# Splitting the first group's layer-norm statistics between VectorE and ScalarE, with reordered start-up work and filler matmuls

A Trainium2 kernel in raw Bass, reviewed for correctness before it was run.

## The reference

~~~python
import math
import jax, jax.numpy as jnp
from jax import lax
import numpy as np
D_MODEL = 1024
BATCH = 1
SEQ = 512
DEPTH = 1
DEC_BATCH = 1
DEC_SEQ = 2048
PAST_LEN = 128
MIX_WIDTH = D_MODEL
FOURIER_WIDTH = D_MODEL // 2
N_FOURIER_GROUPS = 4
FOURIER_GROUP = FOURIER_WIDTH // N_FOURIER_GROUPS
HEAD_DIM = 64
N_HEADS = (MIX_WIDTH - FOURIER_WIDTH) // HEAD_DIM
N_KV_HEADS = 2
Q_PER_KV = N_HEADS // N_KV_HEADS
ATTN_WIDTH = N_HEADS * HEAD_DIM
KV_WIDTH = N_KV_HEADS * HEAD_DIM
IN_WIDTH = FOURIER_WIDTH + ATTN_WIDTH + 2 * KV_WIDTH
WINDOW = 128
BLOCK = 128
D_FF = 4 * D_MODEL
LN_EPS = 1e-5
DEEPNORM_ALPHA = (2.0 * DEPTH) ** 0.25
DEEPNORM_BETA = (8.0 * DEPTH) ** -0.25
NEG_BIG = -1e30
kernel_name = 'hymba_fnet_swa_alibi_deepnorm_encoder'
def layer_norm(x, g, b):
    xf = x.astype(jnp.float32)
    mu = jnp.mean(xf, axis=-1, keepdims=True)
    var = jnp.mean(jnp.square(xf - mu), axis=-1, keepdims=True)
    y = (xf - mu) * lax.rsqrt(var + LN_EPS) * g.astype(jnp.float32) + b.astype(jnp.float32)
    return y.astype(x.dtype)
def alibi_slopes():
    h = jnp.arange(N_HEADS, dtype=jnp.float32)
    return jnp.exp2(-8.0 * (h + 1.0) / N_HEADS)
def fourier_mix(u, w_fourier):
    B, S, _ = u.shape
    ug = u.reshape(B, S, N_FOURIER_GROUPS, FOURIER_GROUP).astype(jnp.float32)
    f = jnp.real(jnp.fft.fft2(ug, axes=(1, 3), norm='ortho')).astype(u.dtype)
    out = jnp.einsum('bsgc,gcd->bsgd', f, w_fourier)
    return out.reshape(B, S, FOURIER_WIDTH)
def windowed_attention(q, k, v, sink_logits):
    B, S, _ = q.shape
    nb = S // BLOCK
    qb = q.reshape(B, nb, BLOCK, N_KV_HEADS, Q_PER_KV, HEAD_DIM)
    def band(t):
        t = t.reshape(B, S, N_KV_HEADS, HEAD_DIM)
        tp = jnp.pad(t, ((0, 0), (WINDOW, WINDOW), (0, 0), (0, 0)))
        tp = tp.reshape(B, nb + 2, BLOCK, N_KV_HEADS, HEAD_DIM)
        return jnp.concatenate([tp[:, :-2], tp[:, 1:-1], tp[:, 2:]], axis=2)
    kb = band(k)
    vb = band(v)
    scale = 1.0 / math.sqrt(HEAD_DIM)
    scores = jnp.einsum('bnqkgd,bnskd->bnkgqs', qb, kb,
                        preferred_element_type=jnp.float32) * scale
    qi = jnp.arange(BLOCK)
    si = jnp.arange(3 * BLOCK)
    rel = si[None, :] - WINDOW - qi[:, None]
    dist = jnp.abs(rel).astype(jnp.float32)
    key_pos = jnp.arange(nb)[:, None] * BLOCK + si[None, :] - WINDOW
    valid = (jnp.abs(rel) <= WINDOW)[None, :, :] & ((key_pos >= 0) & (key_pos < S))[:, None, :]
    slopes = alibi_slopes().reshape(N_KV_HEADS, Q_PER_KV)
    scores = scores - slopes[:, :, None, None] * dist
    scores = jnp.where(valid[None, :, None, None], scores, NEG_BIG)
    sink = sink_logits.astype(jnp.float32).reshape(N_KV_HEADS, Q_PER_KV)[None, None, :, :, None, None]
    m = jnp.maximum(jnp.max(scores, axis=-1, keepdims=True), sink)
    p = jnp.exp(scores - m)
    denom = jnp.sum(p, axis=-1, keepdims=True) + jnp.exp(sink - m)
    probs = (p / denom).astype(v.dtype)
    out = jnp.einsum('bnkgqs,bnskd->bnqkgd', probs, vb)
    return out.reshape(B, S, ATTN_WIDTH)
def encoder_layer(x, w_in, w_fourier, sink_logits, w_out, ln_mix_g, ln_mix_b,
                  w_ff1, w_ff2, ln_ffn_g, ln_ffn_b):
    proj = x @ w_in
    c1 = FOURIER_WIDTH
    c2 = c1 + ATTN_WIDTH
    c3 = c2 + KV_WIDTH
    u = proj[..., :c1]
    q = proj[..., c1:c2]
    k = proj[..., c2:c3]
    v = proj[..., c3:]
    heads = jnp.concatenate([fourier_mix(u, w_fourier),
                             windowed_attention(q, k, v, sink_logits)], axis=-1)
    x = layer_norm(DEEPNORM_ALPHA * x + heads @ w_out, ln_mix_g, ln_mix_b)
    h = jnp.square(jax.nn.relu(x @ w_ff1))
    x = layer_norm(DEEPNORM_ALPHA * x + h @ w_ff2, ln_ffn_g, ln_ffn_b)
    return x
def trunk(x, ln_emb_g, ln_emb_b, w_in, w_fourier, sink_logits, w_out, ln_mix_g, ln_mix_b,
          w_ff1, w_ff2, ln_ffn_g, ln_ffn_b):
    x = layer_norm(x, ln_emb_g, ln_emb_b)
    for l in range(DEPTH):
        x = encoder_layer(x, w_in[l], w_fourier[l], sink_logits[l], w_out[l],
                          ln_mix_g[l], ln_mix_b[l], w_ff1[l], w_ff2[l],
                          ln_ffn_g[l], ln_ffn_b[l])
    return x
def setup_inputs(seed: int = 0) -> dict:
    key = jax.random.key(seed)
    ks = jax.random.split(key, 16)
    f32 = jnp.float32
    nrm = lambda k, shape, s: jax.random.normal(k, shape, f32) * s
    return {
        'x_prompt': nrm(ks[0], (BATCH, SEQ, D_MODEL), 1.0),
        'x_sample': nrm(ks[1], (DEC_BATCH, DEC_SEQ, D_MODEL), 1.0),
        'ln_emb_g': 1.0 + nrm(ks[2], (D_MODEL,), 0.02),
        'ln_emb_b': nrm(ks[3], (D_MODEL,), 0.02),
        'w_in': nrm(ks[4], (DEPTH, D_MODEL, IN_WIDTH), D_MODEL ** -0.5),
        'w_fourier': nrm(ks[5], (DEPTH, N_FOURIER_GROUPS, FOURIER_GROUP, FOURIER_GROUP), FOURIER_GROUP ** -0.5),
        'sink_logits': nrm(ks[6], (DEPTH, N_HEADS), 0.5),
        'w_out': nrm(ks[7], (DEPTH, MIX_WIDTH, D_MODEL), DEEPNORM_BETA * MIX_WIDTH ** -0.5),
        'ln_mix_g': 1.0 + nrm(ks[8], (DEPTH, D_MODEL), 0.02),
        'ln_mix_b': nrm(ks[9], (DEPTH, D_MODEL), 0.02),
        'w_ff1': nrm(ks[10], (DEPTH, D_MODEL, D_FF), D_MODEL ** -0.5),
        'w_ff2': nrm(ks[11], (DEPTH, D_FF, D_MODEL), DEEPNORM_BETA * D_FF ** -0.5),
        'ln_ffn_g': 1.0 + nrm(ks[12], (DEPTH, D_MODEL), 0.02),
        'ln_ffn_b': nrm(ks[13], (DEPTH, D_MODEL), 0.02),
    }
def reference(x_prompt, x_sample, ln_emb_g, ln_emb_b, w_in, w_fourier, sink_logits, w_out,
              ln_mix_g, ln_mix_b, w_ff1, w_ff2, ln_ffn_g, ln_ffn_b):
    y_prompt = trunk(x_prompt, ln_emb_g, ln_emb_b, w_in, w_fourier, sink_logits, w_out,
                     ln_mix_g, ln_mix_b, w_ff1, w_ff2, ln_ffn_g, ln_ffn_b)
    y_sample = trunk(x_sample, ln_emb_g, ln_emb_b, w_in, w_fourier, sink_logits, w_out,
                     ln_mix_g, ln_mix_b, w_ff1, w_ff2, ln_ffn_g, ln_ffn_b)
    return (y_prompt, y_sample)
_drawn_inputs = setup_inputs
def setup_inputs(seed=0):
    import zlib
    import numpy as np
    out = dict(_drawn_inputs(seed))
    spreads = {}
    factors = {'ln_emb_b': 2.796,
     'sink_logits': 8.0,
     'ln_mix_g': 7.653,
     'ln_mix_b': 7.287,
     'ln_ffn_g': 8.284,
     'ln_ffn_b': 7.924}
    for name, (base, spread) in spreads.items():
        noise = np.random.default_rng([zlib.crc32(name.encode()), seed]).standard_normal(out[name].shape)
        drawn = base * np.exp(spread * noise) if base else spread * noise
        out[name] = __import__('jax').numpy.asarray(drawn.astype(out[name].dtype))
    for name, factor in factors.items():
        out[name] = (out[name] * factor).astype(out[name].dtype)
    return out
~~~

## The kernel before

This version passed the check below.

Parts that the change does not touch are left out, as marked.

~~~python
import itertools
import math
from contextlib import ExitStack
import numpy as np
import concourse.bass as bass
from concourse import mybir
F32 = mybir.dt.float32
F32R = mybir.dt.float32r
ACT = mybir.ActivationFunctionType
ALU = mybir.AluOpType
P = 128
D = 1024
KT = D // P
SEQS = ((0, 512), (512, 2048))
TOK = sum(s for _, s in SEQS)
GRP = 512
NG = TOK // GRP
TPG = GRP // P
NT = TOK // P
FOUR = 512
NFG = 4
FOURIER_HALF = P // 2
HD = 64
NH = 8
NKV = 2
QPK = NH // NKV
IN_W = FOUR + NH * HD + 2 * NKV * HD
KROW = NH * HD
VROW = KROW + NKV * HD
FROW = VROW + NKV * HD
UNITS = IN_W // P
FF = 4 * D
EPS = 1e-5
ALPHA = 2.0 ** 0.25
QSCALE = -1.0 / math.sqrt(HD)
BIG = 1e30
UP_GROUPS = ((0, 512), (1024, 384), (1792, 384))
UP_ORDER = (("P1", "A11", "B11"), ("P6", "S2", "T2"), ("P2", "A12", "B21"), ("P5", "S1", "T1"), ("P7", "S3", "T3"),
            ("P4", "A22", "T4"), ("P3", "S4", "B22"))
DOWN_ORDER = (("P1", "A11", "B11"), ("P6", "S2", "T2"), ("P2", "A12", "B21"), ("P7", "S3", "T3"), ("P5", "S1", "T1"),
              ("P4", "A22", "T4"), ("P3", "S4", "B22"))
H_ORDER = ("A11", "A12", "A22", "S1", "S2", "S3", "S4")
T_ORDER = ("T1", "T3", "T4", "T2")
X_SLOT = {b: j for j, (_, _, b) in enumerate(UP_ORDER)}
def first_pair(g):
    return sum(half // P for _, half in UP_GROUPS[:g])
def pair_of(q):
    g = max(g for g in range(len(UP_GROUPS)) if first_pair(g) <= q)
    return g, q - first_pair(g)
def split_mm(tensor, out, w_hi, w_lo, m_hi, m_lo, first, last, again=False):
    tensor.matmul(out, w_lo, m_hi, start=first, stop=False, skip_group_check=again)
    tensor.matmul(out, w_hi, m_lo, start=False, stop=False, skip_group_check=again)
    return tensor.matmul(out, w_hi, m_hi, start=False, stop=last, skip_group_check=again)
def keep_busy(tensor, out, a, b, n):
    for _ in range(n):
        tensor.matmul(out, a, b, start=True, stop=True)
class Phase:
    def __init__(self, nc, ctx, phase, held):
# ... lines 59 to 64 left out
    def sb(self, name, shape, dt=F32):
        return self.ctx.enter_context(self.nc.sbuf_tensor(f"{self.phase}_{name}", shape, dt))
    def ps(self, name, shape):
        return self.ctx.enter_context(self.nc.psum_tensor(f"{self.phase}_{name}", shape, F32))
    def sem(self, name):
        self.used.append(self.nc.alloc_semaphore(f"{self.phase}_{name}"))
# ... lines 71 to 73 left out
def embed_project(nc, held, x, ln_g, ln_b, w_in, ident, ident_d, xn_d, proj_d, w2_d, t_d, w1_d, ws_d, k_raw, place, load_mixing,
                  load_short_unit, load_sine_unit, load_table, stage_st, short_parts):
    FC = 3 * P
    REST = IN_W - FC
    with ExitStack() as ctx:
        al = Phase(nc, ctx, "a", held)
        x_nrm = place[:, 0:TPG * D].rearrange("p (j c) -> p j c", j=TPG)
        xg_own, gain, shift = (place[:, (TPG + i) * D:(TPG + i + 1) * D] for i in range(3))
        w_raw = place[:, (TPG + 3) * D:]
        w_hi = al.sb("w_hi", [P, KT, IN_W], F32R)
        w_lo = al.sb("w_lo", [P, KT, IN_W], F32R)
        shared = k_raw[:].rearrange("p v t -> p (v t)")
        x_in = shared[:, 0:TPG * D].rearrange("p (j c) -> p j c", j=TPG)
        xg = [xg_own, shared[:, TPG * D:(TPG + 1) * D]]
        xt_hi = al.sb("xt_hi", [P, KT, GRP], F32R)
        xt_lo = al.sb("xt_lo", [P, KT, GRP], F32R)
        stage = al.sb("stage", [P, 4, GRP])
        stats = al.sb("stats", [P, TPG, 2, 6])
        mv = al.sb("mv", [P, TPG, 2])
        var_eps = al.sb("var_eps", [P, TPG])
        rstd = al.sb("rstd", [P, TPG])
        mhalf = al.sb("mhalf", [P, TPG])
        eps = al.sb("eps", [P, TPG])
        bank = al.ps("bank", [P, 8, 512])
        gain_in, shift_in, ident_in, mhalf_set = al.sem("gain_in"), al.sem("shift_in"), al.sem("ident_in"), al.sem("mhalf_set")
        w_first = [w_raw[:, k * FC:(k + 1) * FC] for k in range(KT)]
        w_rest = [w_raw[:, at:at + REST] for at in (KT * FC, KT * FC + REST, 0, REST, 2 * REST)]
        WR = len(w_rest)
        w_first_ld, w_rest_ld = al.sems("w_first_ld", KT), al.sems("w_rest_ld", WR)
        w_hi_done, w_split = al.sem("w_hi_done"), al.sem("w_split")
        w_four_hi, w_folded, w_four_split = al.sem("w_four_hi"), al.sem("w_folded"), al.sem("w_four_split")
        x_first_ld = al.sems("x_first_ld", TPG)
        x_ld, x_free = al.sems("x_ld", TPG), al.sem("x_free")
        stats_done, var_done, rstd_done = al.sem("stats_done"), al.sem("var_done"), al.sem("rstd_done")
        xn_ready = al.sem("xn_ready")
        xn_st = al.sems("xn_st", TPG)
        turned, xt_hi_done, xt_done = al.sem("turned"), al.sem("xt_hi_done"), al.sem("xt_done")
        proj_done, stage_done = al.sem("proj_done"), al.sem("stage_done")
        quad_ld, quad_done, t_st = al.sems("quad_ld", 2), al.sem("quad_done"), al.sems("t_st", 2)
        quad = w_raw[:, 0:2 * 4 * 512].rearrange("p (s b c) -> p s b c", s=2, b=4)
        passed = al.sem("passed")
        first_tables, u_short, u_short_ld, u_sine, sine_folds, u_sine_ld, t_raw_ld, (half_fold, ends, bias) = short_parts
        tables_split, short_folded = al.sem("tables_split"), al.sem("short_folded")
        PLAIN = FROW - FC
        def order(first):
            sines = FROW // P + 2
            return list(range(UNITS)) if first else [sines, sines + 1, *range(FROW // P, sines), *range(FROW // P)]
        def folded(k):
            return xg[k // 2 % 2][:, k % 2 * FOUR:(k % 2 + 1) * FOUR]
        def uses(s):
            return len(range(s, UNITS, 4))
        block = al.block()
        @block.sync
        def _(sp):
            for j in range(TPG):
                sp.dma_start(x_in[:, j, :], x[j * P:(j + 1) * P, :]).then_inc(x_first_ld[j], 16)
                if j == 0:
                    sp.dma_start(gain, ln_g.partition_broadcast(P)).then_inc(gain_in, 16)
                    sp.dma_start(shift, ln_b.partition_broadcast(P)).then_inc(shift_in, 16)
            sp.dma_start(ident[:], ident_d).then_inc(ident_in, 16)
            for k in range(KT):
                sp.dma_start(w_first[k], w_in[k * P:(k + 1) * P, 0:FC]).then_inc(w_first_ld[k], 16)
# ... lines 136 to 157 left out
            def store_up(p):
                sp.wait_ge(quad_done, 4 * (NG - 1) + p + 1)
                to = ws_d[p * P:(p + 1) * P, :].rearrange("p (l h c) -> p l h c", l=2, h=2)
                for h in range(2):
                    sp.dma_start(to[:, :, 1 - h, :], quad[:, p, 2 * h:2 * h + 2, :]).then_inc(t_st[p], 16)
            def body(g, more, first=False):
                for j in range(TPG):
                    sp.wait_ge(xn_ready, g * TPG + j + 1)
                    sp.dma_start(xn_d[bass.ds(g * GRP + j * P, P), :], x_nrm[:, j, :]).then_inc(xn_st[j], 16)
                if more:
                    load_quad(g, 0)
# ... lines 169 to 203 left out
            sp.wait_ge(w_folded, KT)
            body(0, True, True)
            with sp.Fori(1, NG - 1) as g:
                body(g, True)
            body(NG - 1, False)
            for s in range(2):
                sp.wait_ge(t_st[s], 16 * (2 * (NG - 1) + 3))
            for j in range(TPG):
                sp.wait_ge(xn_st[j], 16 * (NG + 1))
        @block.gpsimd
        def _(pool):
            def load_x(g):
                for j in range(TPG):
                    pool.wait_ge(x_free, (g - 1) * TPG + j + 1)
                    pool.dma_start(x_in[:, j, :], x[bass.ds(g * GRP + j * P, P), :]).then_inc(x_ld[j], 16)
            def inverse_std_of(j):
                pool.wait_ge(stats_done, j + 1)
                pool.tensor_tensor(var_eps[:, j:j + 1], mv[:, j, 1:2], eps[:, j:j + 1], ALU.add).then_inc(var_done, 1)
                pool.wait_ge(var_done, j + 1)
                pool.tensor_tensor(rstd[:, j:j + 1], var_eps[:, j:j + 1], mhalf[:, j:j + 1], ALU.pow
                                   ).then_inc(rstd_done, 1)
            def inverse_std(g):
                pool.wait_ge(stats_done, g * TPG + TPG)
                pool.tensor_tensor(var_eps[:], mv[:, :, 1], eps[:], ALU.add).then_inc(var_done, 1)
                pool.wait_ge(var_done, g + TPG)
                pool.tensor_tensor(rstd[:], var_eps[:], mhalf[:], ALU.pow).then_inc(rstd_done, 1)
            pool.memset(mhalf[:], -0.5).then_inc(mhalf_set, 1)
            pool.memset(eps[:], EPS).then_inc(mhalf_set, 1)
            pool.wait_ge(mhalf_set, 2)
            for j in range(TPG):
                inverse_std_of(j)
            with pool.Fori(1, NG) as g:
                load_x(g)
                inverse_std(g)
        @block.vector
        def _(dve):
            def w_low_first(k):
                dve.wait_ge(w_hi_done, k + 1)
# ... lines 242 to 251 left out
            def w_low_four(k):
                dve.wait_ge(w_four_hi, k + 1)
                dve.tensor_tensor(w_lo[:, k, FROW:], folded(k), w_hi[:, k, FROW:].bitcast(F32), ALU.subtract
                                  ).then_inc(w_four_split, 1)
            def moments_of(j):
                dve.wait_ge(x_first_ld[j], 16)
                for h in range(2):
                    dve.bn_stats(stats[:, j, h, :], x_in[:, j, h * 512:(h + 1) * 512])
                dve.drain()
                dve.bn_aggr(mv[:, j, :], stats[:, j, :, :]).then_inc(stats_done, 1)
            def moments(g):
                for j in range(TPG):
                    dve.wait_ge(x_ld[j], g * 16)
                    for h in range(2):
                        dve.bn_stats(stats[:, j, h, :], x_in[:, j, h * 512:(h + 1) * 512])
                dve.drain()
                for j in range(TPG):
                    dve.bn_aggr(mv[:, j, :], stats[:, j, :, :]).then_inc(stats_done, 1)
                dve.drain()
            def normalise(g, j, first=False):
                if first and j == 0:
                    dve.wait_ge(gain_in, 16)
                dve.scalar_tensor_tensor(xg[j % 2], x_in[:, j, :], mv[:, j, 0:1], gain, ALU.subtract,
                                         ALU.mult).then_inc(x_free, 1)
                dve.drain()
                if first:
                    dve.wait_ge(rstd_done, j + 1)
                    if j == 0:
                        dve.wait_ge(shift_in, 16)
                dve.wait_ge(turned, g * KT + KT)
                dve.wait_ge(xn_st[j], g * 16 + 16)
                dve.scalar_tensor_tensor(x_nrm[:, j, :], xg[j % 2], rstd[:, j:j + 1], shift, ALU.mult,
                                         ALU.add).then_inc(xn_ready, 1)
            def sums(g, j):
                b = quad[:, j % 2, :, :]
                dve.wait_ge(quad_ld[j % 2], (2 * g + j // 2) * 16 - 16)
                dve.tensor_tensor(b[:, 0, :], b[:, 1, :], b[:, 0, :], ALU.subtract)
                dve.drain()
                dve.tensor_tensor(b[:, 1, :], b[:, 3, :], b[:, 1, :], ALU.subtract)
                dve.drain()
                dve.tensor_tensor(b[:, 3, :], b[:, 3, :], b[:, 0, :], ALU.subtract)
                dve.drain()
                dve.tensor_tensor(b[:, 2, :], b[:, 3, :], b[:, 2, :], ALU.subtract).then_inc(quad_done, 1)
            def xt_lows(g):
                for k in range(KT):
                    dve.wait_ge(xt_hi_done, g * KT + k + 1)
                    dve.tensor_tensor(xt_lo[:, k, :], bank[:, k, :], xt_hi[:, k, :].bitcast(F32),
                                      ALU.subtract).then_inc(xt_done, 1)
            def up_sums(p):
                b = quad[:, p, :, :]
                dve.wait_ge(quad_ld[p], 16 * (2 * (NG - 1) + 1))
                dve.tensor_tensor(b[:, 2, :], b[:, 3, :], b[:, 2, :], ALU.add)
                dve.drain()
                dve.tensor_tensor(b[:, 3, :], b[:, 0, :], b[:, 3, :], ALU.subtract)
                dve.drain()
                dve.tensor_tensor(b[:, 0, :], b[:, 2, :], b[:, 0, :], ALU.subtract)
                dve.drain()
                dve.tensor_tensor(b[:, 1, :], b[:, 1, :], b[:, 0, :], ALU.subtract).then_inc(quad_done, 1)
            for j in range(TPG):
                if j == TPG - 1:
                    for k in range(KT // 2):
                        w_low_first(k)
                moments_of(j)
                dve.drain()
                normalise(0, j, True)
            for k in range(KT // 2, KT):
                w_low_first(k)
            xt_lows(0)
            for k in range(KT):
                w_low_rest(k)
                fold_channels(k)
                if k:
                    w_low_four(k - 1)
            w_low_four(KT - 1)
            dve.drain()
            with dve.Fori(1, NG) as g:
                moments(g)
                dve.wait_ge(rstd_done, g + TPG)
                for j in range(TPG):
                    normalise(g, j)
                for j in (0, 1):
                    sums(g, j)
                xt_lows(g)
                for j in (2, 3):
                    sums(g, j)
            for p in range(2):
                up_sums(p)
            dve.wait_ge(turned, KT * (NG + 1))
            for j in range(TPG):
                dve.wait_ge(xn_st[j], 16 * (NG + 1))
            for i, (raw, hi, lo) in enumerate(first_tables):
                if i == 2:
                    for p in range(2):
# ... lines 345 to 348 left out
                dve.tensor_tensor(lo, raw, hi.bitcast(F32), ALU.subtract).then_inc(tables_split, 1)
                if i == 1:
                    dve.wait_ge(u_short_ld, 48)
                    fold_short(dve, u_short, half_fold, ends, bias).then_inc(short_folded, 1)
            dve.wait_ge(u_sine_ld, 64)
            fold_sine(dve, u_sine, half_fold, sine_folds)
        @block.scalar
        def _(act):
            for s in range(4):
                act.sem_inc(stage_st[s], 16)
            for j in range(TPG):
                act.sem_inc(xn_st[j], 16)
            for s in range(2):
                act.sem_inc(t_st[s], 16)
            act.sem_inc(stage_done, UNITS)
            for k in range(KT):
                act.wait_ge(w_first_ld[k], 16)
                act.copy(w_hi[:, k, 0:FC], w_first[k]).then_inc(w_hi_done, 1)
            def w_high_rest(k):
                act.wait_ge(w_rest_ld[k % WR], 16 * (k // WR + 1))
                act.copy(w_hi[:, k, FC:FROW], w_rest[k % WR][:, 0:PLAIN]).then_inc(w_hi_done, 1)
            def w_high_four(k):
                act.wait_ge(w_folded, k + 1)
                act.copy(w_hi[:, k, FROW:], folded(k)).then_inc(w_four_hi, 1)
            def body(g, first):
                early = 3 if first else KT
                if first:
                    for k in range(early):
                        w_high_rest(k)
                for k in range(KT):
                    act.wait_ge(turned, g * KT + KT + k + 1)
                    act.copy(xt_hi[:, k, :], bank[:, k, :]).then_inc(xt_hi_done, 1)
                if first:
                    for k in range(KT):
                        w_high_four(k)
                        if k + early < KT:
                            w_high_rest(k + early)
                for i, m in enumerate(order(first)):
                    act.wait_ge(proj_done, g * UNITS + i + 1)
                    act.wait_ge(stage_st[i % 4], g * (16 * uses(i % 4)) + (i // 4) * 16 + 16)
                    is_q = m < KROW // P
                    act.mul(stage[:, i % 4, :], bank[:, i % 8, :], QSCALE if is_q else 1.0
                            ).then_inc(stage_done, 1)
            body(0, True)
            with act.Fori(1, NG) as g:
                body(g, False)
        @block.tensor
        def _(pe):
            pe.sem_inc(turned, KT)
            pe.wait_ge(ident_in, 16)
            def body(g, first):
                if first:
                    for j in range(TPG):
                        pe.wait_ge(xn_ready, j + 1)
                        for k in range(KT):
                            mm = pe.transpose(bank[:, k, j * P:(j + 1) * P], x_nrm[:, j, k * P:(k + 1) * P],
                                              ident[:])
                            if j == TPG - 1:
                                mm.then_inc(turned, 1)
                else:
                    pe.wait_ge(xn_ready, g * TPG + TPG)
                    for k in range(KT):
                        pe.wait_ge(stage_done, g * UNITS + (k + 9 if k < UNITS - 8 else k + 1))
                        for j in range(TPG):
                            mm = pe.transpose(bank[:, k, j * P:(j + 1) * P], x_nrm[:, j, k * P:(k + 1) * P],
                                              ident[:])
                        mm.then_inc(turned, 1)
                for i, m in enumerate(order(first)):
                    out = bank[:, i % 8, :]
                    if i >= 8:
                        pe.wait_ge(stage_done, g * UNITS + UNITS + i - 7)
                    for k in range(KT):
                        if first and m in (0, FC // P):
                            pe.wait_ge(w_split, (KT if m else 0) + k + 1)
                        if first and m == FROW // P:
# ... lines 424 to 427 left out
                        mm = split_mm(pe, out, w_hi[:, k, cols], w_lo[:, k, cols], xt_hi[:, k, :],
                                      xt_lo[:, k, :], k == 0, k == KT - 1)
                    mm.then_inc(proj_done, 1)
            body(0, True)
            with pe.Fori(1, NG) as g:
                body(g, False)
def half_sums(u, n, op):
    q, half = n // 4, n // 2
    return [(u[..., 1:q + 1], u[..., n - 1:n - 1 - q:-1], op),
            (u[..., half - 1:half - 1 - q:-1], u[..., half + 1:half + 1 + q], op)]
def end_terms(dve, ends, bias, e, u, size):
    count = u.shape[1] if len(u.shape) == 3 else 1
    first, middle = (u[:, :, at] if len(u.shape) == 3 else u[:, at:at + 1] for at in (0, size // 2))
    dve.tensor_tensor(ends[:, e:e + count, 0], first, middle, ALU.add)
    dve.tensor_tensor(ends[:, e:e + count, 1], first, middle, ALU.subtract)
    dve.drain()
    dve.tensor_scalar(bias[:, e:e + count, :], ends[:, e:e + count, :], 1.0 / math.sqrt(size), None, ALU.mult)
def fold_short(dve, u_short, half_fold, ends, bias):
    size = SEQS[0][1]
    halves = half_fold.rearrange("p h (i s) -> p h i s", i=4)
    parts = ((slice(0, 2), ALU.subtract), (slice(2, 4), ALU.add))
    for tiles, op in parts:
        for h, (a, b, _) in enumerate(half_sums(u_short[:, tiles, :], size, op)):
            dve.tensor_tensor(halves[:, h, tiles, :], a, b, op)
    end_terms(dve, ends, bias, 0, u_short[:, 2:4, :], size)
    dve.drain()
    to = u_short.rearrange("p i t -> p (i t)")[:, 0:1024].rearrange("p (k i s) -> p k i s", k=2, i=4)
# ... lines 455 to 468 left out
def fourier(nc, held, proj_d, mixing, ident, u_short, sine_folds, short_table, tables, raw_tables, t_ld, folding, heads_d, stage_st,
            out_st, load_keys_values, load_queries):
    SHORT, LONG = (size for _, size in SEQS)
    ODD, HALF = 512, LONG // 8
    COUNT, WIDE, STEP = even_columns(LONG)
    EVEN = COUNT * STEP
# ... lines 475 to 477 left out
    COS_AT = (0, EVEN + ODD)
    SIN_AT = (EVEN + 2 * ODD, EVEN)
# ... lines 480 to 482 left out
    N = len(units)
    LEFT_ROW = (HD, 0, HD + 32, 32)
    BY_ACT, BY_DVE = range(0, 5), (4, 5, 6)
    LEFT_SHORT = (7, 4)
    ENDS = {0: 0, 3: 2, 4: 3, 5: 4, 6: 5}
    with ExitStack() as ctx:
        al = Phase(nc, ctx, "b", held)
        chan, wf, in_ld = mixing
        half_fold, ends, bias = folding
        t_last = al.sb("t_last", [P, 2, 2, W], F32R)
        tables = [*tables, *((t_last[:, i, 0, :], t_last[:, i, 1, :]) for i in range(2))]
# ... lines 494 to 508 left out
        U_LD = {"sine0": 32, "sine1": 32, "left_short": 64, "left": 64, "cosine0": 16, "cosine1": 16}
# ... lines 510 to 523 left out
        def y_read(n, part):
            return ([(y_act, 2 * n + part + 1)] if n in BY_ACT else []) + (
                [(y_dve, 2 * BY_DVE.index(n) + part + 1)] if n in BY_DVE else [])
        def mix_bank(i):
            return 2 + 3 * (1 - i % 2)
# ... lines 529 to 577 left out
        def _(dve):
            def fold(n):
# ... lines 580 to 583 left out
                dve.drain()
                for h, (a, b, op) in enumerate(half_sums(u, size, ALU.add if cosine else ALU.subtract)):
                    dve.tensor_tensor(half_fold[:, h, 0:q], a, b, op)
                if cosine:
                    end_terms(dve, ends, bias, ENDS[n], u, size)
                dve.drain()
                for kind in range(2):
# ... lines 591 to 602 left out
            def take_cosines(n):
                i = n - 5
                for part in range(2):
                    dve.wait_ge(summed, 2 * n + part + 1)
                    for half in range(2):
                        lanes = slice(half * HD, (half + 1) * HD)
                        y = y_long[lanes, 2 * i + half, :]
                        src, to = (bank[lanes, 4, 0:ODD], y[:, EVEN:]) if part else (
                            bank[lanes, 2:4, 0:WIDE], y[:, 0:EVEN].rearrange("p (c w) -> p c w", w=STEP)[:, :, 0:WIDE])
                        last = dve.tensor_scalar(to, src, bias[lanes, ENDS[n], part:part + 1], None, ALU.add)
                    last.then_inc(y_dve, 1)
            def take_left_rest(n, part):
# ... lines 615 to 759 left out
        def _(pe):
            def turn(n):
# ... lines 762 to 764 left out
                for kind in range(2):
# ... lines 766 to 769 left out
                    mm.then_inc(turned, 1)
            def sums(n, part):
                if n > 1 or n and part:
                    for sem, count in y_read({(3, 0): 0, (4, 0): 2}.get((n, part), n - 1), 1 if n == 3 else part):
# ... lines 774 to 808 left out
            def mix_short():
# ... lines 810 to 812 left out
                for i in range(2 * NFG):
                    if i >= 3:
                        pe.wait_ge(short_act if i % 2 else short_dve, (i - 3) // 2 + 1)
                    pe.matmul(bank[:, 5 + i % 3, 0:EVEN0 + ODD0], mix[:, i // 2, i % 2, :], y_short[:, i // 2, :],
                              start=True, stop=True).then_inc(mixed_short, 1)
            def mix_long():
                for i in range(2 * NFG):
# ... lines 820 to 848 left out
def attend(nc, held, bias_d, ident, operands, load_queries, heads_d, fourier_st, ot_st, load_w_out, load_first_heads):
    AHEAD = {"scores": 6, "bias": 5, "exp": 4, "turn": 3, "high": 2, "rest": 1, "values": 0}
    NB = NT
    PT_BANK = (0, 1, 2, 0, 1, 2, 0, 1)
    PT_BACK = (2, 2, 5, 3, 3, 3, 3, 3)
    V_ORDER = (3, 4, 0, 1, 2)
    HIGH_K = ((0, 2), (1, 0), (1, 4))
    LOW_K = ((0, 4), (1, 2), (1, 6), (2, 4))
    with ExitStack() as ctx:
# ... lines 858 to 878 left out
        BIAS_PARTS = (slice(0, 2), slice(2, NH))
# ... lines 880 to 890 left out
        FIRST, MID, LAST = (1, 2), (0, 1, 2), (0, 1)
# ... lines 892 to 933 left out
        def _(sp):
            for part, heads in enumerate(BIAS_PARTS):
                sp.dma_start(bias[:, heads, :], bias_d[:, heads, :]).then_inc(bias_in[part], 16)
            sp.wait_ge(bias_in[1], 16)
            load_w_out(sp)
# ... lines 939 to 967 left out
        def _(dve):
# ... lines 969 to 989 left out
            def denominators(b, s):
# ... lines 991 to 994 left out
                dve.drain()
            def normalise(b, s):
                wait(dve, tr_done, b - 1)
                if isinstance(b, int) and b == 0:
# ... lines 999 to 1029 left out
        def _(act):
# ... lines 1031 to 1039 left out
            def exponentials(b, s, h, kbs):
                w = len(kbs) * P
                act.wait_ge(biased, b * NH + h + 1)
                act.activation(prob[:, h % 4, 0:w], prob[:, h % 4, 0:w], ACT.Exp, bias=nmax[:, s, h:h + 1],
                               scale=-1.0, accum_out=esum[:, s, h:h + 1]).then_inc(exp_done, 1)
            def high_p(b, s, h, kbs):
                w = len(kbs) * P
# ... lines 1047 to 1168 left out
def mix_rows(n):
    g, q, half = pair_of(n // 2)[0], pair_of(n // 2)[1], n % 2
    tok0 = UP_GROUPS[g][0] + half * UP_GROUPS[g][1] + q * P
    return slice(tok0, tok0 + P)
def mix_out(nc, held, xn_d, heads_d, ln_g, ln_b, ident, place, place2, w_ld, x1_d, xb_d, first_tiles, ot_st, mixed_st,
            load_x_first, load_w_first):
    with ExitStack() as ctx:
# ... lines 1176 to 1205 left out
        def _(sp):
            sp.dma_start(gain, ln_g.partition_broadcast(P)).then_inc(const_in, 16)
            sp.dma_start(shift, ln_b.partition_broadcast(P)).then_inc(const_in, 16)
            for n in range(NT):
                sp.wait_ge(x1_done, n + 1)
# ... lines 1211 to 1223 left out
        def _(pool):
# ... lines 1225 to 1230 left out
            def inverse_std(n):
                s = n % 2
                pool.wait_ge(stats_done, n + 1)
                pool.tensor_tensor(var_eps[:, s:s + 1], mv[:, s, 1:2], eps[:], ALU.add).then_inc(var_done, 1)
                pool.wait_ge(var_done, n + 1)
                pool.tensor_tensor(rstd[:, s:s + 1], var_eps[:, s:s + 1], mhalf[:], ALU.pow
                                   ).then_inc(rstd_done, 1)
            pool.memset(eps[:], EPS).then_inc(const_set, 1)
            pool.memset(mhalf[:], -0.5).then_inc(const_set, 1)
# ... lines 1240 to 1286 left out
        def _(dve):
# ... lines 1288 to 1292 left out
            def norm(n):
# ... lines 1294 to 1307 left out
                dve.drain()
                dve.bn_aggr(mv[:, s, :], stats[:, s, :, :]).then_inc(stats_done, 1)
                dve.drain()
                if n == 0:
# ... lines 1312 to 1314 left out
                dve.drain()
                dve.wait_ge(rstd_done, n + 1)
                if n >= 2:
                    dve.wait_ge(turned, n - 1)
# ... lines 1319 to 1381 left out
def mlp_up(nc, held, xb_d, w1_d, ws_d, h_d, first, xb_st, h_st, h_sum_st, load_down):
    NP = FF // (2 * P)
    NPROD = len(UP_ORDER)
    W_SLOT = {"A11": (0, 0), "A12": (0, 1), "S1": (0, 2), "S2": (0, 3), "A22": (1, 0), "S3": (1, 1), "S4": (1, 2)}
    BANK = {"P1": 0, "P2": 0, "P6": 1, "P7": 1, "P5": 2, "P3": 2, "P4": 3}
    with ExitStack() as ctx:
# ... lines 1388 to 1390 left out
        NFIRST = len(x_first_ld)
# ... lines 1392 to 1415 left out
        LAST = len(UP_GROUPS) - 1
# ... lines 1417 to 1717 left out
def load_step(sp, step, slot, loaded, h_d, w2_d, t_d):
# ... lines 1719 to 1721 left out
    _, a, b = DOWN_ORDER[j]
    sp.dma_start(slot[:, 512 - size:512], h_d[H_ORDER.index(a), k * P:(k + 1) * P, col:col + size]).then_inc(loaded, 16)
    src, at = (w2_d, raw[b]) if b in raw else (t_d, T_ORDER.index(b))
    sp.dma_start(slot[:, 512:1024], src[k * P:(k + 1) * P, at * 512:at * 512 + 512]).then_inc(loaded, 16)
def mlp_down(nc, held, x1_d, h_d, w2_d, t_d, ln_g, ln_b, out_d, raw_first, op_ld, last_pair):
    NK = FF // (2 * P)
    NPROD = len(DOWN_ORDER)
    NQ = max(half for _, half in UP_GROUPS) // P
    R = 8
    LAST = len(UP_GROUPS) - 1
    steps = [(g, j, k) for g in range(len(UP_GROUPS)) for j in range(NPROD) for k in range(NK)]
    SET = {"P1": 0, "P6": 1, "P2": 0, "P7": 1, "P5": 0, "P4": 1, "P3": 0}
# ... lines 1734 to 1736 left out
    with ExitStack() as ctx:
# ... lines 1738 to 1772 left out
        def _(sp):
# ... lines 1774 to 1787 left out
            def store_y(g, half):
                for t in range(tiles(g)):
                    sp.wait_ge(y_done, ln_order.index((g, half, t)) + 1)
                    sp.dma_start(out_d[token_rows(g, half, t), :], acc[:, half, t, :]).then_inc(y_st[half][t], 16)
            for n, (g, j, k) in enumerate(steps):
# ... lines 1793 to 1800 left out
                if n == 12:
                    sp.dma_start(gain[:], ln_g.partition_broadcast(P)).then_inc(const_in, 16)
                    sp.dma_start(shift[:], ln_b.partition_broadcast(P)).then_inc(const_in, 16)
                if (j, k) == (1, 8):
                    if g:
# ... lines 1806 to 1819 left out
        def _(pool):
            def inverse_std(i):
                _, half, t = ln_order[i]
                c = half * NQ + t
                pool.wait_ge(stats_done, i + 1)
                pool.tensor_tensor(var_eps[:, c:c + 1], mv[:, c, 1:2], eps[:], ALU.add).then_inc(var_done, 1)
                pool.wait_ge(var_done, i + 1)
                pool.tensor_tensor(rstd[:, c:c + 1], var_eps[:, c:c + 1], mhalf[:], ALU.pow).then_inc(rstd_done, 1)
            pool.memset(eps[:], EPS).then_inc(const_set, 1)
            pool.memset(mhalf[:], -0.5).then_inc(const_set, 1)
# ... lines 1830 to 1833 left out
        def _(act):
# ... lines 1835 to 1839 left out
            def copy_p1(g, t):
                act.wait_ge(step_done, steps.index((g, 0, NK - 1)) + 1)
                act.wait_ge(read["P7"], first_pair(g))
                act.copy(p1[:, t, :], bank[:, g % 2, t, :]).then_inc(read["P1"], 1)
# ... lines 1844 to 1848 left out
        def _(dve):
# ... lines 1850 to 1863 left out
            def evict(g, j, t):
# ... lines 1865 to 1868 left out
                else:
                    dve.wait_ge(step_done, steps.index((g, j, NK - 1)) + 1)
                if prod in ("P6", "P7"):
                    dve.wait_ge(read["P1"], first_pair(g) + t + 1)
# ... lines 1873 to 1891 left out
            def moments(g, half, t, begin=0):
# ... lines 1893 to 1896 left out
                dve.drain()
                dve.bn_aggr(mv[:, c, :], stats[:, c, :, :]).then_inc(stats_done, 1)
                dve.drain()
                dve.scalar_tensor_tensor(acc[:, half, t, :], acc[:, half, t, :], mv[:, c, 0:1], gain[:],
                                         ALU.subtract, ALU.mult)
            def normalise(g, half, t):
                c = half * NQ + t
                dve.drain()
                dve.wait_ge(rstd_done, ln_order.index((g, half, t)) + 1)
                dve.scalar_tensor_tensor(acc[:, half, t, :], acc[:, half, t, :], rstd[:, c:c + 1], shift[:],
                                         ALU.mult, ALU.add).then_inc(y_done, 1)
            for n, (g, j, k) in enumerate(steps):
                low(n)
# ... lines 1910 to 1934 left out
        def _(pe):
            FREED = {"P1": ("P4", -1), "P6": ("P3", -1), "P2": ("P1", 0), "P7": ("P6", 0), "P5": ("P2", 0),
                     "P4": ("P7", 0), "P3": ("P5", 0)}
            AGAIN = ("P2", "P7", "P3")
# ... lines 1939 to 1951 left out
            TAIL = len(steps) - 6
# ... lines 1953 to 1963 left out
def build(nc, d, s, y):
    held = []
    with ExitStack() as ctx:
        ident = ctx.enter_context(nc.sbuf_tensor("ac_ident", [P, P], F32))
        snk = ctx.enter_context(nc.sbuf_tensor("c_snk", [P, NH], F32))
        ctx.enter_context(nc.sbuf_tensor("pad", [P, 24], F32))
        vt_raw = ctx.enter_context(nc.sbuf_tensor("c_vt_raw", [P, TOK], F32))
        wf = vt_raw[:, 0:NFG * P].rearrange("p (g d) -> p g d", d=P)
        chan = vt_raw[:, NFG * P:3 * NFG * P].rearrange("p (g i r) -> p g i r", i=2, r=P)
        q_raw = ctx.enter_context(nc.sbuf_tensor("c_q_raw", [P, 2, NH, P], F32))
        k_raw = ctx.enter_context(nc.sbuf_tensor("c_k_raw", [P, NKV, TOK], F32))
        u_short = q_raw[:].rearrange("p s h t -> p (s h t)").rearrange("p (i t) -> p i t", t=SEQS[0][1])
        u_short_ld = nc.alloc_semaphore("b_u_short_ld")
# ... lines 1977 to 1980 left out
        t_raw_ld = [nc.alloc_semaphore(f"b_t_raw_ld{i}") for i in range(5)]
        in_ld, snk_in, v_ld = (nc.alloc_semaphore(name) for name in ("b_in_ld", "c_snk_in", "c_v_ld"))
        k_ld = [nc.alloc_semaphore(f"c_k_ld{g}") for g in range(NG)]
# ... lines 1984 to 1995 left out
        u_sine_ld = nc.alloc_semaphore("b_u_sine_ld")
        stage_st = [nc.alloc_semaphore(f"a_stage_st{slot}") for slot in range(4)]
# ... lines 1998 to 2010 left out
        with ExitStack() as over:
            for i, width in enumerate((wide[0], wide[1], wide[1])):
                if i == 2:
                    at = 2 * (wide[0] + wide[1])
                    rest = over.enter_context(nc.sbuf_tensor("b_folding", [P, (TPG + 3) * D - at], F32))
                tile = over.enter_context(nc.sbuf_tensor(f"b_table{i}", [P, 2, width], F32R))
# ... lines 2017 to 2020 left out
        place_ab = parts.enter_context(nc.sbuf_tensor("ab_place", [P, (TPG + 3) * D + 4 * IN_W], F32))
# ... lines 2022 to 2026 left out
        with ExitStack() as stages:
            q_ld = [nc.alloc_semaphore(f"c_q_ld{slot}") for slot in range(2)]
            out_st = [nc.alloc_semaphore(f"b_out_st{i}") for i in range(5)]
# ... lines 2030 to 2046 left out
            x_more = stages.enter_context(nc.sbuf_tensor("u_x_first", [P, 3, 4 * 512], F32))
# ... lines 2048 to 2054 left out
            x_ld = [nc.alloc_semaphore(f"u_x_first_ld{j}") for j in range(3)]
            w_ld = [nc.alloc_semaphore(f"u_w_ld{slot}") for slot in range(2)]
            w_out_ld = [nc.alloc_semaphore(f"d_w_ld{k}") for k in range(KT)]
            ot_st = [nc.alloc_semaphore(f"c_ot_st{slot}") for slot in range(2)]
            mixed_st = [nc.alloc_semaphore(f"d_mixed_st{slot}") for slot in range(2)]
# ... lines 2060 to 2067 left out
            with ExitStack() as mixing:
                place = mixing.enter_context(nc.sbuf_tensor("d_place", [P, KT * D], F32))
                h_raw = mixing.enter_context(nc.sbuf_tensor("d_h_raw", [P, 2, KT, P], F32))
                xn = mixing.enter_context(nc.sbuf_tensor("d_xn", [P, 2, D], F32))
                h_ld = [nc.alloc_semaphore(f"d_h_ld{slot}") for slot in range(2)]
                xn_ld = [nc.alloc_semaphore(f"d_xn_ld{slot}") for slot in range(2)]
# ... lines 2074 to 2086 left out
            h_st = {c: nc.alloc_semaphore(f"u_h{c}_st") for c in (11, 21, 22)}
            h_sum_st = nc.alloc_semaphore("u_h_sum_st")
            op_ld = [nc.alloc_semaphore(f"e_op_ld{slot}") for slot in range(8)]
# ... lines 2090 to 2097 left out
def kernel(x_prompt, x_sample, ln_emb_g, ln_emb_b, w_in, w_fourier, sink_logits, w_out, ln_mix_g, ln_mix_b,
# ... lines 2099 to 2114 left out
    d = {k: nc.dram_tensor(k, v.shape, F32, kind="ExternalInput").ap() for k, v in host.items()}
# ... lines 2116 to 2118 left out
    s = {k: nc.dram_tensor(f"s_{k}", shape, F32, kind="Internal").ap() for k, shape in scratch.items()}
    y = nc.dram_tensor("y", (TOK, D), F32, kind="ExternalOutput").ap()
# ... lines 2121 to 2124 left out
~~~

## The change

The change shortens the start of the embedding and projection phase. ScalarE, otherwise waiting for weights, computes mean and variance of token tiles 2 and 3 with a Copy and a biased Square that accumulate along the row, while VectorE keeps tiles 0 and 1. VectorE's centre and scale steps are separated, so it can take the second tile's moments while GpSimd forms the first inverse deviation. A few filler matmuls between the first transposes keep TensorE active.

~~~diff
--- before.py
+++ after.py
@@ -104,8 +104,12 @@
         w_four_hi, w_folded, w_four_split = al.sem("w_four_hi"), al.sem("w_folded"), al.sem("w_four_split")
         x_first_ld = al.sems("x_first_ld", TPG)
         x_ld, x_free = al.sems("x_ld", TPG), al.sem("x_free")
         stats_done, var_done, rstd_done = al.sem("stats_done"), al.sem("var_done"), al.sem("rstd_done")
+        ACT_TILES = (2, 3)
+        sums_of = al.sb("sums", [P, 4])
+        act_stats = al.sem("act_stats")
+        unused = xt_lo[:].rearrange("p k t -> p (k t)")
         xn_ready = al.sem("xn_ready")
         xn_st = al.sems("xn_st", TPG)
         turned, xt_hi_done, xt_done = al.sem("turned"), al.sem("xt_hi_done"), al.sem("xt_done")
         proj_done, stage_done = al.sem("proj_done"), al.sem("stage_done")
@@ -216,15 +220,18 @@
                 for j in range(TPG):
                     pool.wait_ge(x_free, (g - 1) * TPG + j + 1)
                     pool.dma_start(x_in[:, j, :], x[bass.ds(g * GRP + j * P, P), :]).then_inc(x_ld[j], 16)
             def inverse_std_of(j):
-                pool.wait_ge(stats_done, j + 1)
+                if j in ACT_TILES:
+                    pool.wait_ge(act_stats, ACT_TILES.index(j) + 1)
+                else:
+                    pool.wait_ge(stats_done, j + 1)
                 pool.tensor_tensor(var_eps[:, j:j + 1], mv[:, j, 1:2], eps[:, j:j + 1], ALU.add).then_inc(var_done, 1)
                 pool.wait_ge(var_done, j + 1)
                 pool.tensor_tensor(rstd[:, j:j + 1], var_eps[:, j:j + 1], mhalf[:, j:j + 1], ALU.pow
                                    ).then_inc(rstd_done, 1)
             def inverse_std(g):
-                pool.wait_ge(stats_done, g * TPG + TPG)
+                pool.wait_ge(stats_done, g * TPG + TPG - len(ACT_TILES))
                 pool.tensor_tensor(var_eps[:], mv[:, :, 1], eps[:], ALU.add).then_inc(var_done, 1)
                 pool.wait_ge(var_done, g + TPG)
                 pool.tensor_tensor(rstd[:], var_eps[:], mhalf[:], ALU.pow).then_inc(rstd_done, 1)
             pool.memset(mhalf[:], -0.5).then_inc(mhalf_set, 1)
@@ -267,18 +274,27 @@
                 dve.drain()
                 for j in range(TPG):
                     dve.bn_aggr(mv[:, j, :], stats[:, j, :, :]).then_inc(stats_done, 1)
                 dve.drain()
-            def normalise(g, j, first=False):
-                if first and j == 0:
+            def centre_first(j):
+                if j == 0:
                     dve.wait_ge(gain_in, 16)
+                if j in ACT_TILES:
+                    dve.wait_ge(act_stats, ACT_TILES.index(j) + 1)
                 dve.scalar_tensor_tensor(xg[j % 2], x_in[:, j, :], mv[:, j, 0:1], gain, ALU.subtract,
                                          ALU.mult).then_inc(x_free, 1)
                 dve.drain()
-                if first:
-                    dve.wait_ge(rstd_done, j + 1)
-                    if j == 0:
-                        dve.wait_ge(shift_in, 16)
+            def scale_first(j):
+                dve.wait_ge(rstd_done, j + 1)
+                if j == 0:
+                    dve.wait_ge(shift_in, 16)
+                dve.wait_ge(xn_st[j], 16)
+                dve.scalar_tensor_tensor(x_nrm[:, j, :], xg[j % 2], rstd[:, j:j + 1], shift, ALU.mult,
+                                         ALU.add).then_inc(xn_ready, 1)
+            def normalise(g, j):
+                dve.scalar_tensor_tensor(xg[j % 2], x_in[:, j, :], mv[:, j, 0:1], gain, ALU.subtract,
+                                         ALU.mult).then_inc(x_free, 1)
+                dve.drain()
                 dve.wait_ge(turned, g * KT + KT)
                 dve.wait_ge(xn_st[j], g * 16 + 16)
                 dve.scalar_tensor_tensor(x_nrm[:, j, :], xg[j % 2], rstd[:, j:j + 1], shift, ALU.mult,
                                          ALU.add).then_inc(xn_ready, 1)
@@ -306,16 +322,21 @@
                 dve.drain()
                 dve.tensor_tensor(b[:, 0, :], b[:, 2, :], b[:, 0, :], ALU.subtract)
                 dve.drain()
                 dve.tensor_tensor(b[:, 1, :], b[:, 1, :], b[:, 0, :], ALU.subtract).then_inc(quad_done, 1)
-            for j in range(TPG):
+            moments_of(0)
+            dve.drain()
+            centre_first(0)
+            moments_of(1)
+            dve.drain()
+            scale_first(0)
+            for j in range(1, TPG):
+                centre_first(j)
                 if j == TPG - 1:
-                    for k in range(KT // 2):
+                    for k in range(2):
                         w_low_first(k)
-                moments_of(j)
-                dve.drain()
-                normalise(0, j, True)
-            for k in range(KT // 2, KT):
+                scale_first(j)
+            for k in range(2, KT):
                 w_low_first(k)
             xt_lows(0)
             for k in range(KT):
                 w_low_rest(k)
@@ -360,8 +381,19 @@
                 act.sem_inc(xn_st[j], 16)
             for s in range(2):
                 act.sem_inc(t_st[s], 16)
             act.sem_inc(stage_done, UNITS)
+            def moments_by_sums(i, j):
+                act.wait_ge(x_first_ld[j], 16)
+                act.activation(unused[:, 0:D], x_in[:, j, :], ACT.Copy, accum_out=sums_of[:, 2 * i:2 * i + 1])
+                act.drain()
+                act.mul(sums_of[:, 2 * i + 1:2 * i + 2], sums_of[:, 2 * i:2 * i + 1], -1.0 / (D * math.sqrt(D)))
+                act.mul(mv[:, j, 0:1], sums_of[:, 2 * i:2 * i + 1], 1.0 / D)
+                act.drain()
+                act.activation(unused[:, 0:D], x_in[:, j, :], ACT.Square, bias=sums_of[:, 2 * i + 1:2 * i + 2],
+                               scale=1.0 / math.sqrt(D), accum_out=mv[:, j, 1:2]).then_inc(act_stats, 1)
+            for i, j in enumerate(ACT_TILES):
+                moments_by_sums(i, j)
             for k in range(KT):
                 act.wait_ge(w_first_ld[k], 16)
                 act.copy(w_hi[:, k, 0:FC], w_first[k]).then_inc(w_hi_done, 1)
             def w_high_rest(k):
@@ -404,8 +436,10 @@
                             mm = pe.transpose(bank[:, k, j * P:(j + 1) * P], x_nrm[:, j, k * P:(k + 1) * P],
                                               ident[:])
                             if j == TPG - 1:
                                 mm.then_inc(turned, 1)
+                        if j in (1, 2):
+                            keep_busy(pe, bank[:, KT - 1, 3 * P:4 * P], x_nrm[:, 0, 0:P], ident[:], 5)
                 else:
                     pe.wait_ge(xn_ready, g * TPG + TPG)
                     for k in range(KT):
                         pe.wait_ge(stage_done, g * UNITS + (k + 9 if k < UNITS - 8 else k + 1))
~~~

## The check

The check is the build for the chip, then a run in the instruction-level simulator with its race detector on. The run must end, and the outputs must be finite and agree with the reference within bounds. The ways it can end:

A. it passes
B. a data race: two accesses to the same memory (SBUF, PSUM or DRAM) that nothing orders, a PSUM bank conflict among them
C. a semaphore race: a wait that different increments can meet, or an increment or clear that is not ordered with a wait and can change what the wait sees
D. deadlock or hang: instructions wait on each other for ever, whether the build finds the cycle, the simulator stops, or the run times out
E. NaN or inf turns up in an output or on the way
F. wrong values: finite, but they differ from the reference by more than the check allows
G. a read of memory that was never written or still holds another tile's data, or an access out of bounds
H. the build refuses the kernel: no space, an operand or instruction that the hardware rules do not allow, or a check of the builder such as low-precision accumulation
I. the chip stops the program with an error

## The review, before the run

**Statistics in `mv`.** ScalarE writes `mv[:, j, 0:1]` with a `mul`, drains, then writes `mv[:, j, 1:2]` as the accumulator of the Square that carries `.then_inc(act_stats, 1)`. Arrival of `act_stats` therefore covers both columns. VectorE waits `ACT_TILES.index(j) + 1`, that is 1 for tile 2 and 2 for tile 3, before it reads the mean. GpSimd waits the same values before it reads the variance. VectorE rewrites `mv` in `moments(1)` only after `scale_first(3)` has waited `rstd_done >= 4`, so GpSimd's reads are finished.

**Counts.**
- `stats_done` now gets 2 in the first group and 4 per later trip. The loop's wait is `g * TPG + TPG - len(ACT_TILES)` = 4g + 2, which is 6 at g=1 and equals 2 + 4.
- `var_done` and `rstd_done` still reach 4 and then gain one per trip.
- `x_free` still rises in tile order, and `w_split` still rises in k order, because `w_low_first` runs 0, 1, then 2 to 7.

**Dropped wait.** `scale_first` no longer waits on `turned`. At g=0 that wait was for 8, which `pe.sem_inc(turned, KT)` supplied unconditionally, and `x_nrm` has no earlier reader. The `xn_st[j]` wait stays, so ScalarE's increment remains ordered before the stores' increments.

**`xg` reuse.** `scale_first(0)` reads slot 0. `centre_first(1)` writes slot 1 and drains, and only then does `centre_first(2)` write slot 0. The same spacing protects slot 1 for tile 3. Every centre is drained before its scale reads it.

**`x_in` reuse.** ScalarE's reads of tiles 2 and 3 finish before `act_stats`. VectorE's centre follows, then `x_free`, then GpSimd's reload.

**Scratch in `xt_lo`.** `unused[:, 0:D]` is `xt_lo[:, 0:2, :]`. VectorE's `xt_lows(0)` overwrites it after waiting `act_stats >= 2` in `centre_first(3)`, and TensorE reads it only later. Inside one tile, the Copy and the Square are separated by drains. Between tiles, the Square of tile 2 and the Copy of tile 3 write the same scratch with no drain. That is a write after a write on one in-order engine, and nobody reads the bytes. `take_cosines` in the passing version signals two writes with one increment on the last, so completion in program order is already relied upon. This is the place that deserves the least trust.

**ScalarE read after write.** The accumulator into `sums_of` is drained before both `mul`s, and the `mul`s are drained before the Square reads its bias.

**PSUM.** `keep_busy` writes `bank[:, 7, 384:512]`, the columns of tile 3 and k=7, with start and stop set. The Trainium skill's PSUM page says a starting matmul clears written-bits over the bank but not data, so tiles 0 to 2 in that bank survive. The tile 3 transpose overwrites the filler. Later groups already transpose over old projection data, so transposes do overwrite. ScalarE reads no bank until `turned` passes 8, after the fillers. Their operands are ready: `xn_ready` and `ident_in` have been waited for.

**Deadlock.** ScalarE's new work needs only `x_first_ld[2]` and `[3]`. VectorE's early `w_low_first(0..1)` needs ScalarE's copies, which follow that work and depend only on loads. No cycle.

**Numerics.** With D = 1024 the Square gives (x/32 − mean/32)², and its row sum is the biased variance, as `bn_aggr` gives. The scratch is F32R, but the skill's activation-table page says the accumulator adds the fp32 results, so rounding of the scratch should not enter.

**Space and legality.** `sums` adds 16 bytes per partition. The visible tensors held in this phase come to about 211,870 of roughly 212,990 usable bytes, tight but with about 1 KB left if the hidden lines add little. One more semaphore is harmless. An accumulator output on an activation is already used for Exp.

Chances: A 80, B 8, C 2, D 1, E 1, F 2, G 1, H 4, I 1.

Forecast: A.

## The result

The version failed with a data race.

~~~text
RaceCondition: Single-core race (core 0)
WRITE(a_xt_lo) without proper synchronization with prior op WRITE(a_xt_lo) which is Activation instruction #4, but this WRITE is only synchronized with Activation instructions through #3.
Prior Instruction I-822 : ACT Activation out=[dt.float32r@a_xt_lo_set:[[4096, 128], [1, 1024]], dt.float32@a_mv_set+5:[[8, 128], [1, 1]]] in=[dt.float32@c_k_raw_set+2048:[[5120, 128], [1, 1024]], dt.float32@a_sums_set+1:[[4, 128], [1, 1]], 0.03125, 0] func=ActivationFunctionType.Square  update:S[a_act_stats]++1
Current Instruction I-824 : ACT Activation wait:S[a_x_first_ld3]>=16 out=[dt.float32r@a_xt_lo_set:[[4096, 128], [1, 1024]], dt.float32@a_sums_set+2:[[4, 128], [1, 1]]] in=[dt.float32@c_k_raw_set+3072:[[5120, 128], [1, 1024]], 0, 1, 0] func=ActivationFunctionType.Copy 
~~~

## The repair

A later version passed the same check. Against the failing version:

~~~diff
--- before.py
+++ after.py
@@ -378,24 +378,24 @@
             for s in range(4):
                 act.sem_inc(stage_st[s], 16)
             for j in range(TPG):
                 act.sem_inc(xn_st[j], 16)
             for s in range(2):
                 act.sem_inc(t_st[s], 16)
             act.sem_inc(stage_done, UNITS)
             def moments_by_sums(i, j):
                 act.wait_ge(x_first_ld[j], 16)
-                act.activation(unused[:, 0:D], x_in[:, j, :], ACT.Copy, accum_out=sums_of[:, 2 * i:2 * i + 1])
+                act.activation(unused[:, 2 * i * D:(2 * i + 1) * D], x_in[:, j, :], ACT.Copy, accum_out=sums_of[:, 2 * i:2 * i + 1])
                 act.drain()
                 act.mul(sums_of[:, 2 * i + 1:2 * i + 2], sums_of[:, 2 * i:2 * i + 1], -1.0 / (D * math.sqrt(D)))
                 act.mul(mv[:, j, 0:1], sums_of[:, 2 * i:2 * i + 1], 1.0 / D)
                 act.drain()
-                act.activation(unused[:, 0:D], x_in[:, j, :], ACT.Square, bias=sums_of[:, 2 * i + 1:2 * i + 2],
+                act.activation(unused[:, (2 * i + 1) * D:(2 * i + 2) * D], x_in[:, j, :], ACT.Square, bias=sums_of[:, 2 * i + 1:2 * i + 2],
                                scale=1.0 / math.sqrt(D), accum_out=mv[:, j, 1:2]).then_inc(act_stats, 1)
             for i, j in enumerate(ACT_TILES):
                 moments_by_sums(i, j)
             for k in range(KT):
                 act.wait_ge(w_first_ld[k], 16)
                 act.copy(w_hi[:, k, 0:FC], w_first[k]).then_inc(w_hi_done, 1)
             def w_high_rest(k):
                 act.wait_ge(w_rest_ld[k % WR], 16 * (k // WR + 1))
                 act.copy(w_hi[:, k, FC:FROW], w_rest[k % WR][:, 0:PLAIN]).then_inc(w_hi_done, 1)
~~~

## Which parts matter

Each of these was run through the same check:

- only the part of the repair at lines 387 to 387 (from `act.activation(unused[:, 0:D], x_in[:, j, :], ACT.Copy, accum_out=sums`) of the failing version: passed the check
- only the part of the repair at lines 392 to 392 (from `act.activation(unused[:, 0:D], x_in[:, j, :], ACT.Square, bias=sums_of`) of the failing version: passed the check

## Why

**The fault.** Each call of `moments_by_sums` writes two full-row results that nobody reads, and both go to one place. The Copy writes `unused[:, 0:D]`, and the Square writes `unused[:, 0:D]` again. `unused` is a view of `xt_lo`, and D is 1024.

Inside one call the two writes are ordered, because two `act.drain()` lines stand between them. From one call to the next nothing orders them. The Square is the last line of the call and carries only `.then_inc(act_stats, 1)`. The next call begins with `act.wait_ge(x_first_ld[j], 16)` and goes straight to its Copy. That wait is on a load, so it says nothing about the earlier Square. ScalarE never waits on `act_stats`; only VectorE and GpSimd do.

**How the message comes about.** Take the Activation-engine instructions in code order for i=0, j=2: Copy is 1, the first `act.mul` is 2, the second is 3, the Square is 4. The second drain follows the two `mul`s, so it covers instructions through 3. No drain follows the Square before the next Copy. This agrees with "Activation instruction #4" and "only synchronized with Activation instructions through #3".

The operands confirm the pair:
- The prior instruction writes `a_mv_set+5`, which is tile 2, column 1 (2·2+1). It reads `x_in` at 2048, the start of tile 2, and its bias from `a_sums_set+1`.
- The current one is a Copy that waits on `a_x_first_ld3`, reads at 3072 and accumulates into `a_sums_set+2`. That is i=1, j=3.
- Both write 1024 elements of `a_xt_lo` from its start.

The accumulator outputs do not overlap. The collision is only in the discarded full-row output.

**The repair.** It gives each of the four writes its own quarter. The Copies take 0:D and 2D:3D, and the Squares take D:2D and 3D:4D. `xt_lo` holds 8·512 = 4096 elements per partition, which is exactly 4·D, so all four fit.

The runs of parts show that either line is enough alone:
- With only the Copy line changed, tile 3's Copy moves to 2D:3D. The two Squares still share 0:D, but tile 3's two drains stand between them.
- With only the Square line changed, the two Copies share 0:D, again with drains between. Tile 2's Square has moved to D:2D.

The full repair is therefore wider than needed. It is a cure and not a way round the checker: the two writes no longer touch the same bytes, so their order does not matter. An `act.drain()` at the head of the call should also order the pair (not run).

The fillers in `keep_busy`, the dropped `turned` wait, the new counts and the split of `normalise` are the same in the failing and the repaired version. They have nothing to do with this failure.

**Not settled.** No run shows what values the failing version would have given without the race detector.

## On a chip

Probably only the checker objects: what either write leaves in the overlapping bytes is never read, the accumulators are separate, and VectorE overwrites `xt_lo` only after `act_stats` reaches 2, which comes after drains that follow the first Square. This rests on the code. The skill page on VectorE measures stale same-engine reads after writes, but nothing shown measures two unordered ScalarE writes to the same bytes.

## The review in hindsight

The review found the exact pair and still forecast A, with 8 for B. The step that went wrong is "That is a write after a write on one in-order engine, and nobody reads the bytes." It assumed that issue order on one engine satisfies the race detector for two overlapping writes, and that a value nobody reads is exempt.

The precedent offered does not support this. In `take_cosines` the two writes go to different lanes, `slice(half * HD, (half + 1) * HD)`. They never overlap, and the single increment is for waits elsewhere. It shows nothing about overlapping writes on one engine without a drain.

The code pointed the other way. Where VectorE writes `xg[j % 2]` again in `centre_first`, a `dve.drain()` stands in between, and the review itself relied on those drains for `xg`. For `unused[:, 0:D]` across the two calls there is none, as the review itself noted. The review called this the place that deserved the least trust, but closed it with an argument about readers and engine order, where an ordering line or separate bytes were needed.

## What to carry to other kernels

When hand-synchronised ScalarE or VectorE code discards a result into scratch, treat that scratch as a real destination: list every write to it, across calls of the helper as well as inside one, and find the drain or wait that orders each overlapping pair. The race detector objected here to two overlapping writes of one engine with no drain or wait between them that covers the earlier one, although no one reads the bytes. Before leaning on a precedent for same-engine order, check that its accesses overlap and that no drain or wait orders them. Where room allows, separate slots remove the question between these writes; whatever uses the scratch next must still be ordered after them.
